# A change to a kernel

A Trainium2 kernel in Tile for eight cores. Each change is traced through the code before it is run; then its result is given, and at the end why.

## The inputs

From the reference program:

~~~python
D_MODEL = 2048
BATCH = 1
SEQ = 512
DEPTH = 1
CTX_LEN = 256
GRID_W = 64
ROPE_BASE = 10000.0
EPS = 1e-6
NEG = -1e30
BLOCK = 128
MLA_HEADS = 8
MLA_NOPE = 128
MLA_ROPE = 64
MLA_V = 128
MLA_Q_RANK = 512
MLA_KV_RANK = 512
MLA_WIDTH = MLA_HEADS * MLA_V
SWA_HEADS = 16
SWA_KV_HEADS = 4
SWA_GROUP = SWA_HEADS // SWA_KV_HEADS
SWA_HEAD_DIM = 64
SWA_WIDTH = SWA_HEADS * SWA_HEAD_DIM
SWA_KV_WIDTH = SWA_KV_HEADS * SWA_HEAD_DIM
WINDOW = 128
IN_SPLITS = (MLA_Q_RANK, MLA_KV_RANK, MLA_ROPE, MLA_WIDTH,
             SWA_WIDTH, SWA_KV_WIDTH, SWA_KV_WIDTH, SWA_WIDTH,
             D_MODEL, D_MODEL)
IN_WIDTH = 512 + 512 + 64 + 1024 + 1024 + 256 + 256 + 1024 + 2 * D_MODEL
kernel_name = "hybrid_mla_swa_sink_gated_dit_block"
_drawn_inputs = setup_float32
def setup_float32(seed: int = 0) -> dict:
    key = jax.random.key(0)
    ks = jax.random.split(key, 20)
    D = D_MODEL
    def nrm(k, shape, fan_in):
        return jax.random.normal(k, shape, jnp.float32) * (fan_in ** -0.5)
    return {
        "x": jax.random.normal(ks[0], (BATCH, SEQ, D), jnp.float32),
        "c": jax.random.normal(ks[1], (BATCH, D), jnp.float32),
        "ctx": jax.random.normal(ks[2], (BATCH, CTX_LEN, D), jnp.float32),
        "c_ctx": jax.random.normal(ks[3], (D,), jnp.float32),
        "w_ada": nrm(ks[4], (DEPTH, D, 3 * D), D),
        "b_ada": 0.02 * jax.random.normal(ks[5], (DEPTH, 3 * D), jnp.float32),
        "norm_g": 1.0 + 0.02 * jax.random.normal(ks[6], (DEPTH, D), jnp.float32),
        "w_in": nrm(ks[7], (DEPTH, D, IN_WIDTH), D),
        "b_in": 0.02 * jax.random.normal(ks[8], (DEPTH, IN_WIDTH), jnp.float32),
        "q_norm_g": 1.0 + 0.02 * jax.random.normal(ks[9], (DEPTH, MLA_Q_RANK), jnp.float32),
        "kv_norm_g": 1.0 + 0.02 * jax.random.normal(ks[10], (DEPTH, MLA_KV_RANK), jnp.float32),
        "w_uq": nrm(ks[11], (DEPTH, MLA_Q_RANK, MLA_HEADS * (MLA_NOPE + MLA_ROPE)), MLA_Q_RANK),
        "w_ukv": nrm(ks[12], (DEPTH, MLA_KV_RANK, MLA_HEADS * (MLA_NOPE + MLA_V)), MLA_KV_RANK),
        "sink": jax.random.normal(ks[13], (DEPTH, SWA_HEADS), jnp.float32),
        "w_branch_a": nrm(ks[14], (DEPTH, MLA_WIDTH, D), MLA_WIDTH),
        "w_branch_b": nrm(ks[15], (DEPTH, SWA_WIDTH, D), SWA_WIDTH),
        "w_out": nrm(ks[16], (DEPTH, D, D), D),
        "final_g": 1.0 + 0.02 * jax.random.normal(ks[17], (D,), jnp.float32),
    }
def setup_float32(seed=0):
    import zlib
    import numpy as np
    out = dict(_drawn_inputs(seed))
    spreads = {}
    factors = {'b_ada': 5.177,
     'norm_g': 8.0,
     'b_in': 7.587,
     'q_norm_g': 8.0,
     'kv_norm_g': 8.0,
     'sink': 8.0,
     'final_g': 2.826}
    for name, (base, spread) in spreads.items():
        noise = np.random.default_rng([zlib.crc32(name.encode()), seed]).standard_normal(out[name].shape)
        drawn = base * np.exp(spread * noise) if base else spread * noise
        out[name] = __import__('jax').numpy.asarray(drawn.astype(out[name].dtype))
    for name, factor in factors.items():
        out[name] = (out[name] * factor).astype(out[name].dtype)
    return out
def setup_inputs():
    return {k: jnp.asarray(v).astype(jnp.bfloat16) for k, v in setup_float32(0).items()}
~~~

## The kernel

This version passes the check below.

~~~python
import numpy as np
import ml_dtypes
from concourse import mybir, bass
ALL = ("core_a", "core_b", "hbm")
G = [list(range(8))]
bf = mybir.dt.bfloat16
hf = mybir.dt.float16
f32 = mybir.dt.float32
AF = mybir.ActivationFunctionType
OP = mybir.AluOpType
AX = mybir.AxisListType
EPS = 1e-6
NP, KV = 2048, 512
def input_shard_spec():
    return {
        "x": (None, None, ALL),
        "ctx": (None, None, ALL),
        "norm_g": (None, ALL),
        "w_uq": (None, None, ALL),
        "w_ukv": (None, None, ALL),
        "sink": (None, ALL),
        "w_branch_a": (None, None, ALL),
        "w_branch_b": (None, None, ALL),
        "w_out": (None, None, ALL),
        "final_g": (ALL,),
    }
def _tables():
    n = np.arange(16, dtype=np.float32)
    inv = (10000.0 ** (-n / 16)).astype(np.float32)
    s = np.arange(512)
    pos = [(s // 64).astype(np.float32), (s % 64).astype(np.float32)]
    cos = np.zeros((128, 512), np.float32)
    sin = np.zeros((128, 512), np.float32)
    perm = np.zeros((128, 128), np.float32)
    for d in range(128):
        e = d % 64
        ang = pos[e // 32] * inv[e % 16]
        cos[d], sin[d] = np.cos(ang), np.sin(ang)
        if e % 32 < 16:
            perm[d + 16, d] = -1.0
        else:
            perm[d - 16, d] = 1.0
    q = np.arange(128)[:, None]
    k = np.arange(128)[None, :]
    mprev = np.where(k >= q, 0.0, -1e30)
    mnext = np.where(k <= q, 0.0, -1e30)
    cb = np.concatenate([np.eye(128), perm, mprev, mnext], axis=1).astype(ml_dtypes.bfloat16)
    rows = [t[:64].T.reshape(4, 128, 64).transpose(1, 0, 2) for t in (cos, sin)]
    sgn = np.where(np.arange(64) % 32 < 16, -1.0, 1.0).astype(np.float32)
    mix = np.concatenate([cos[:64], sin[:64]], axis=0)
    first = np.concatenate([mix, rows[0].reshape(128, 256), (rows[1] * sgn).reshape(128, 256)], axis=1)
    return first.astype(np.float16), np.concatenate([cos, sin], axis=1).astype(np.float16), cb
def kernel(tc, ins, outs):
    nc = tc.nc
    out = outs[0]
    rt_np, cs_np, cb_np = _tables()
    rt_d = nc.inline_tensor(rt_np, name="rt_tab")
    cs_d = nc.inline_tensor(cs_np, name="cs_tab")
    cb_d = nc.inline_tensor(cb_np, name="cb_tab")
    pid = nc.sync.partition_id()
    pidv = nc.vector.partition_id()
    w_in, b_in, w_ada, b_ada = ins["w_in"], ins["b_in"], ins["w_ada"], ins["b_ada"]
    V, S, T, P = nc.vector, nc.scalar, nc.tensor, nc.gpsimd
    with (
        tc.sbuf_pool(name="sb", bufs=1) as sb,
        tc.sbuf_pool(name="wk", bufs=2) as wk,
        tc.psum_pool(name="pa", bufs=3) as pa,
        tc.psum_pool(name="ps", bufs=2) as psS,
        tc.psum_pool(name="pt", bufs=1) as pt,
        tc.manual_schedule(),
    ):
        xs = sb.tile([128, 6, 256], bf, name="xs")
        CT = sb.tile([32, 128], bf, name="CT")
        VA = sb.tile([8, 128], bf, name="VA")
        VT = sb.tile([16, 128], bf, name="VT")
        cb = sb.tile([128, 512], bf, name="cb")
        wad = [sb.tile([128, 16, 256], bf, tag="wad%d" % i, name="wad%d" % i) for i in range(3)]
        bB = sb.tile([128, 72], bf, name="bB")
        def ld_ada(s, k0, k1):
            nc.sync.dma_start(
                out=wad[s][:, k0:k1, :],
                in_=w_ada[0, k0 * 128:k1 * 128, bass.ds(pid * 256 + s * 2048, 256)].rearrange("(k p) c -> p k c", p=128))
        def ld_win(t, off, n):
            nc.sync.dma_start(out=t, in_=w_in[0, :, bass.ds(pid * n + off, n)].rearrange("(k p) c -> p k c", p=128))
        def vcol(row, src, n):
            nc.sync.dma_start(out=VT[row - 8:row - 8 + n, :], in_=src)
        ones = sb.tile([128, 128], bf, name="ones")
        mhalf = sb.tile([128, 12], f32, name="mhalf")
        V.memset(mhalf[:], -0.5)
        V.memset(ones[:], 1.0)
        warm = sb.tile([1, 4], f32, name="warm")
        nc.sync.dma_start(out=xs[:, 0:4, :], in_=ins["x"][0].rearrange("(t p) c -> p t c", p=128))
        nc.sync.dma_start(out=cb[:], in_=cb_d[:])
        nc.scalar.dma_start(out=xs[:, 4:6, :], in_=ins["ctx"][0].rearrange("(t p) c -> p t c", p=128))
        nc.scalar.dma_start(out=CT[0:16, :], in_=ins["c"][0].rearrange("(k p) -> k p", p=128))
        nc.scalar.dma_start(out=CT[16:32, :], in_=ins["c_ctx"][:].rearrange("(k p) -> k p", p=128))
        S.activation(warm[:], mhalf[0:1, 0:4], AF.Tanh)
        ld_ada(1, 0, 8)
        ld_ada(0, 0, 8)
        nc.sync.dma_start(out=VA[0:2, :], in_=ins["norm_g"][0].rearrange("(k p) -> k p", p=128))
        nc.sync.dma_start(
            out=VA[2:8, :], in_=b_ada[0].rearrange("(s c) -> s c", s=3)[:, bass.ds(pid * 256, 256)].rearrange("s (k p) -> s k p", p=128))
        identb, perm, mprev, mnext = (cb[:, i * 128:(i + 1) * 128] for i in range(4))
        idh = sb.tile([128, 128], hf, name="idh")
        ident = idh[:]
        wA = sb.tile([128, 16, 128], bf, name="wA")
        wB = sb.tile([128, 16, 72], bf, name="wB")
        wQ = sb.tile([128, 16, 128], bf, name="wQ", tag="wq0")
        wGA = sb.tile([128, 16, 128], bf, name="wGA", tag="wq1")
        wGB = sb.tile([128, 16, 128], bf, name="wGB", tag="wgb")
        wMA = sb.tile([128, 16, 256], bf, name="wMA")
        wMB = sb.tile([128, 16, 256], bf, name="wMB")
        cst = sb.tile([128, 1024], hf, name="cst")
        rtab = sb.tile([128, 1024], hf, name="rtab")
        mixT = rtab[:, 0:512]
        cosR, sinR = (rtab[:, a:a + 256].rearrange("p (t c) -> p t c", t=4) for a in (512, 768))
        cosT, sinT = cst[:, 0:512], cst[:, 512:1024]
        wuq = sb.tile([128, 4, 256], bf, name="wuq")
        wukv = sb.tile([128, 4, 256], bf, name="wukv")
        fgb = sb.tile([128, 256], bf, name="fgb")
        skb = sb.tile([128, 2], bf, name="skb")
        ssx = sb.tile([128, 6], f32, name="ssx")
        SX = sb.tile([128, 8, 6], f32, name="SX")
        hT = sb.tile([128, 6, 2, 128], hf, name="hT")
        H = sb.tile([128, 6, 8, 2, 128], hf, name="H")
        cg = sb.tile([128, 768], hf, name="cg")
        CGM = sb.tile([128, 8192], hf, name="CGM")
        CG1 = CGM[:, 0:4096].rearrange("p (r c) -> p r c", r=8)
        CG2 = CGM[:, 4096:6144].rearrange("p (r c) -> p r c", r=8)
        cs = sb.tile([128, 6], f32, name="cs")
        CS = sb.tile([128, 2, 8, 4], f32, name="CS")
        bkp = sb.tile([128, 6, 8], hf, name="bkp")
        BKP = sb.tile([128, 8, 6, 8], hf, name="BKP")
        bkv = sb.tile([128, 6, 64], hf, name="bkv")
        BKV = sb.tile([128, 8, 6, 64], hf, name="BKV")
        hb = sb.tile([128, 512], bf, name="hb")
        HB = sb.tile([128, 2, 8, 256], bf, name="HB")
        ha = sb.tile([128, 512], bf, name="ha")
        HA = sb.tile([128, 8, 512], bf, name="HA")
        mg = sb.tile([128, 4, 2, 128], bf, name="mg")
        MG = CGM[:].bitcast(bf).rearrange("p (h r i c) -> p h r i c", h=4, r=8, i=2)
        YGf = [t[:].rearrange(pat).bitcast(f32)[:, 0:8 * 131].rearrange("p (r c) -> p r c", r=8)
               for t, pat in ((wMA, "p k c -> p (k c)"), (wMB, "p k c -> p (k c)"), (wad[2], "p k c -> p (k c)"))]
        YGf += [t.rearrange("p r c -> p (r c)").bitcast(f32)[:, 0:8 * n].rearrange("p (r c) -> p r c", r=8) for t, n in ((HB[:, 0], 64), (HA[:], 67))]
        YG = [t.bitcast(bf) for t in YGf]
        YS = [t[:, :, 128:131] for t in YGf[0:3]] + [YGf[4][:, :, 64:67]]
        ygs = sb.tile([128, 2, 131], f32, name="ygs")
        shared = [wMA, wMB, wad[2], SX, H, CGM, CS, BKP, BKV, HB, HA]
        with tc.collective(replica_groups=G, shared_outs=[t[:] for t in shared], sems=24) as cc:
            sem_i = iter(cc.sems)
            def bcast(pairs, pats):
                sem = next(sem_i)
                inc = 0
                for (dst, src), pat in zip(pairs, pats):
                    inc += cc.remote_dma_broadcast_einops(dst, src, remote_sem=sem, repeat=pat, exact_deps=False)
                cc.wait_inc(sem, inc, acquire=[d for d, _ in pairs])
            def after_here(*tiles):
                for t in tiles:
                    P.memset(t, 0.0)
            for t in range(6):
                j = wk.tile([128, 256], bf, tag="junk%d" % (t in (3, 5)), bufs=1)
                if t in (3, 5):
                    S.activation(j[:], xs[:, t, :], AF.Square, accum_out=ssx[:, t:t + 1])
                else:
                    V.scalar_tensor_tensor(j[:], xs[:, t, :], 1.0, xs[:, t, :], OP.mult, OP.mult, accum_out=ssx[:, t:t + 1])
            bcast([(SX[:], ssx[:])], ["R p c -> S p R c"])
            after_here(wad[1][0:1, 8, 0:1])
            for k0, k1 in ((8, 14), (14, 16)):
                ld_ada(1, k0, k1)
                ld_ada(0, k0, k1)
            ld_win(wA[:], 0, 128)
            vcol(16, ins["q_norm_g"][0].rearrange("(k p) -> k p", p=128), 4)
            vcol(20, ins["kv_norm_g"][0].rearrange("(k p) -> k p", p=128), 4)
            vcol(8, b_in[0, bass.ds(pid * 128, 128)].rearrange("(k p) -> k p", p=128), 1)
            vcol(9, b_in[0, 1088:3136].rearrange("(s c) -> s c", s=2)[:, bass.ds(pid * 128, 128)], 2)
            vcol(11, b_in[0, bass.ds(pid * 128 + 3648, 128)].rearrange("(k p) -> k p", p=128), 1)
            vcol(12, b_in[0, 4672:8768].rearrange("(s c) -> s c", s=2)[:, bass.ds(pid * 256, 256)].rearrange("s (k p) -> s k p", p=128), 4)
            th = sb.tile([32, 128], f32, name="th")
            sc = sb.tile([32, 128], f32, name="sc")
            scb = sb.tile([32, 128], hf, name="scb")
            S.activation(th[:], CT[:], AF.Tanh, scale=0.5)
            V.tensor_copy(idh[:], identb)
            V.scalar_tensor_tensor(sc[:], th[:], 1.0, CT[:], OP.add, OP.mult)
            V.tensor_scalar(scb[:], sc[:], 0.5, None, OP.mult)
            tp = pt.tile([128, 1024], hf, tag="tr")
            tpb = tp[:, 64:128].bitcast(bf)
            T.transpose(tp[:, 0:32], scb[:], ident[0:32, 0:32])
            sT = sb.tile([128, 2, 16], hf, name="sT")
            V.tensor_copy(sT[:], tp[:, 0:32].rearrange("p (a k) -> p a k", a=2))
            def acc_tile(name):
                return pa.tile([128, 512], f32, tag="acc", bufs=2, name=name)
            def out_tile(name, dt=f32):
                return pa.tile([128, 2048 // (4 if dt == f32 else 2)], dt, tag="aO", bufs=1, name=name)
            xT = [psS.tile([128, 1024], f32, tag="S", name="xT%d" % i) for i in range(2)]
            ad = [pa.tile([128, 512], f32, tag="acc" if i < 2 else "aO", bufs=2 if i < 2 else 1, name="ad%d" % i) for i in range(3)]
            ad.append(pt.tile([128, 512], f32, tag="tr", name="ad3"))
            va = sb.tile([128, 8], f32, name="va")
            vt0 = sb.tile([128, 2], f32, name="vt0")
            tva = xT[0][:, 768:896].bitcast(bf)
            def ada(k0, k1):
                for k in range(k0, k1):
                    for s in range(2):
                        for i in range(2):
                            T.matmul(ad[2 * s + i][:, 0:2], lhsT=wad[s][:, k, i * 128:(i + 1) * 128], rhs=sT[:, :, k], start=(k == 0), stop=(k == 15))
            ada(0, 8)
            def warm_up(n):
                for _ in range(n):
                    T.matmul(xT[1][:, 768:1024], lhsT=identb, rhs=cb[:, 0:256], start=True, stop=True)
            warm_up(2)
            sxs = sb.tile([128, 6], f32, name="sxs")
            V.tensor_reduce(sxs[:], SX[:].rearrange("p r c -> p c r"), AX.X, OP.add)
            V.tensor_scalar(sxs[:], sxs[:], 1.0 / NP, EPS, OP.mult, OP.add)
            rsx = sb.tile([128, 6], f32, name="rsx")
            P.tensor_tensor(rsx[:], sxs[:], mhalf[:, 0:6], OP.pow)
            dg = sb.tile([128, 6, 128], hf, name="dg", tag="xn")
            for t in range(6):
                V.tensor_scalar(dg[:, t, :], ident, rsx[:, t:t + 1], None, OP.mult)
                for i in range(2):
                    T.matmul(xT[i][:, t * 128:(t + 1) * 128], lhsT=xs[:, t, i * 128:(i + 1) * 128], rhs=dg[:, t, :], start=True, stop=True)
            T.transpose(tva[:, 0:8], VA[:], identb[0:8, 0:8])
            V.tensor_copy(va[:], tva[:, 0:8])
            V.tensor_scalar(vt0[:], va[:, 4:6], 1.0, None, OP.add)
            ada(8, 16)
            Gs = sb.tile([128, 2, 2], f32, name="Gs")
            Sh = sb.tile([128, 2, 2], f32, name="Sh")
            for i in range(2):
                V.tensor_scalar(Gs[:, i, :], ad[2 + i][:, 0:2], vt0[:, i:i + 1], va[:, i:i + 1], OP.add, OP.mult)
                S.activation(Sh[:, i, :], ad[i][:, 0:2], AF.Identity, bias=va[:, 2 + i:3 + i])
            def ld_wMA(k0, k1):
                nc.sync.dma_start(
                    out=wMA[:, k0:k1, :],
                    in_=w_in[0, k0 * 128:k1 * 128, bass.ds(pid * 256 + 4672, 256)].rearrange("(k p) c -> p k c", p=128))
            for t0, t1 in ((0, 1), (1, 2), (2, 3), (3, 4), (4, 6)):
                a = 0 if t0 < 4 else 1
                if t0 == 4:
                    after_here(wMA[0:1, 4, 0:1])
                    ld_wMA(4, 8)
                    ld_wMA(8, 16)
                for i in range(2):
                    src = xT[i][:, t0 * 128:t1 * 128].rearrange("p (t c) -> p t c", c=128)
                    if i == 0:
                        V.tensor_scalar(hT[:, t0:t1, i, :], src, Gs[:, i, a:a + 1], Sh[:, i, a:a + 1], OP.mult, OP.add)
                    else:
                        S.activation(hT[:, t0:t1, i, :], src, AF.Identity, scale=Gs[:, i, a:a + 1], bias=Sh[:, i, a:a + 1])
                bcast([(H[:, t], hT[:, t]) for t in range(t0, t1)], ["R p i c -> S p R i c"] * (t1 - t0))
                if t0 == 0:
                    V.memset(wMA[0:1, 0, 0:1], 0.0)
                    ld_wMA(0, 4)
            after_here(wB[0:1, 0, 0:1])
            ld_win(wB[:, :, 0:64], 3136, 64)
            ld_win(wB[:, :, 64:72], 1024, 8)
            nc.sync.dma_start(out=bB[:, 0:64], in_=b_in[0:1, bass.ds(pid * 64 + 3136, 64)].to_broadcast([128, 64]))
            nc.sync.dma_start(out=bB[:, 64:72], in_=b_in[0:1, bass.ds(pid * 8 + 1024, 8)].to_broadcast([128, 8]))
            wps = acc_tile("wps")
            for _ in range(7):
                T.matmul(wps[:], lhsT=identb, rhs=cb[:], start=True, stop=True)
            tv = pt.tile([128, 1024], bf, tag="tr", name="tv")
            vt = sb.tile([128, 24], f32, name="vt")
            gown = sb.tile([128, 1], f32, name="gown")
            hm = sb.tile([128, 8], f32, name="hm")
            T.transpose(tv[:, 0:16], VT[:], identb[0:16, 0:16])
            V.tensor_copy(vt[:, 8:24], tv[:, 0:16])
            V.tensor_copy(gown[:], vt[:, bass.ds(pidv + 16, 1)])
            V.tensor_scalar(hm[:], vt[:, 8:16], 0.5, None, OP.mult)
            sq = sb.tile([128, 768], bf, name="sq")
            def lat_mm(t0, t1, ps):
                for k in range(16):
                    T.matmul(ps, lhsT=wA[:, k, :], rhs=H[:, t0:t1, k // 2, k % 2, :], start=(k == 0), stop=(k == 15))
                sl = slice(t0 * 128, t1 * 128)
                V.tensor_scalar(cg[:, sl], ps, vt[:, 8:9], gown[:], OP.add, OP.mult)
                S.activation(sq[:, sl], ps, AF.Square, bias=vt[:, 8:9])
            def lat_send(c0, c1):
                pss = pt.tile([128, 512], f32, tag="tr", name="pss")
                for t in range(c0, c1):
                    T.matmul(pss[:, t:t + 1], lhsT=sq[:, t * 128:(t + 1) * 128], rhs=ones[:, 0:1], start=True, stop=True)
                V.tensor_copy(cs[:, c0:c1], pss[:, c0:c1])
                gdst, h = (CG1, 0) if c0 == 0 else (CG2, 1)
                bcast([(gdst, cg[:, c0 * 128:c1 * 128]), (CS[:, h, :, 0:c1 - c0], cs[:, c0:c1])], ["R p c -> S p R c"] * 2)
            tm = sb.tile([128, 4, 512], bf, name="tm")
            def mgate(j, k0, k1, halves=(0, 1)):
                for k in range(k0, k1):
                    for h in halves:
                        T.matmul(pm[j][:, h * 512:h * 512 + 256], lhsT=wMA[:, k, j * 128:(j + 1) * 128], rhs=H[:, 2 * h:2 * h + 2, k // 2, k % 2, :],
                                 start=(k == 0), stop=(k == 15))
            def mgate_done(j):
                S.activation(tm[:, j, :].rearrange("p (h c) -> p h c", h=2), pm[j][:].rearrange("p (h c) -> p h c", h=2)[:, :, 0:256],
                             AF.Tanh, bias=hm[:, 4 + j:5 + j], scale=0.5)
            def kv_mm(t0, t1):
                for t in range(t0, t1):
                    o = psb[:, t * 72:(t + 1) * 72]
                    for k in range(16):
                        T.matmul(o, lhsT=H[:, t, k // 2, k % 2, :], rhs=wB[:, k, :], start=(k == 0), stop=(k == 15))
            pm = [psS.tile([128, 1024], f32, tag="S", name="pm%d" % j) for j in range(2)]
            def lat(t0, t1):
                pl = acc_tile("pl%d" % t0)
                lat_mm(t0, t1, pl[:, 0:(t1 - t0) * 128])
            lat(0, 1)
            lat(1, 2)
            mgate(0, 0, 4, (0,))
            lat(2, 3)
            mgate(1, 0, 4, (0,))
            lat(3, 4)
            mgate(0, 0, 4, (1,))
            lat_send(0, 4)
            after_here(wuq[0:1, 0, 0:1], wukv[0:1, 0, 0:1], rtab[0:1, 0:1])
            nc.sync.dma_start(out=wuq[:, :, 0:192], in_=ins["w_uq"][0].rearrange("(k p) c -> p k c", p=128))
            nc.sync.dma_start(out=wukv[:], in_=ins["w_ukv"][0].rearrange("(k p) c -> p k c", p=128))
            nc.sync.dma_start(out=rtab[:], in_=rt_d[:])
            mgate(1, 0, 4, (1,))
            mgate(0, 4, 8)
            mgate(1, 4, 8)
            mgate(0, 8, 12)
            psb = out_tile("psb")
            lat(4, 6)
            kv_mm(0, 6)
            bb = bB[:].unsqueeze(1).to_broadcast([128, 6, 72])
            pb6 = psb[:, 0:432].rearrange("p (t c) -> p t c", t=6)
            V.tensor_tensor(bkp[:], pb6[:, :, 64:72], bb[:, :, 64:72], OP.add)
            lat_send(4, 6)
            bcast([(BKP[:], bkp[:])], ["R p t c -> S p R t c"])
            V.tensor_tensor(bkv[:], pb6[:, :, 0:64], bb[:, :, 0:64], OP.add)
            bcast([(BKV[:], bkv[:])], ["R p t c -> S p R t c"])
            mgate(0, 12, 16)
            mgate_done(0)
            mgate(1, 8, 16)
            mgate_done(1)
            wbr = sb.tile([128, 16, 256], bf, tag="wad0", name="wbr")
            wbb, wba = wbr[:, 0:8, :], wbr[:, 8:16, :]
            wo = sb.tile([128, 16, 256], bf, tag="wad1", name="wo")
            after_here(wQ[0:1, 0, 0:1])
            ld_win(wQ[:], 2112, 128)
            ld_win(wGA[:], 1088, 128)
            nc.sync.dma_start(out=cst[:], in_=cs_d[:])
            nc.sync.dma_start(out=skb[:], in_=ins["sink"][0:1, :].to_broadcast([128, 2]))
            ld_win(wGB[:], 3648, 128)
            ld_ada(2, 0, 16)
            nc.sync.dma_start(out=wo[:], in_=ins["w_out"][0].rearrange("(k p) c -> p k c", p=128))
            ld_win(wMB[:], 6720, 256)
            nc.sync.dma_start(out=wba, in_=ins["w_branch_a"][0].rearrange("(k p) c -> p k c", p=128))
            nc.sync.dma_start(out=wbb, in_=ins["w_branch_b"][0].rearrange("(k p) c -> p k c", p=128))
            nc.sync.dma_start(out=fgb[:], in_=ins["final_g"][:].unsqueeze(0).to_broadcast([128, 256]))
            ga = sb.tile([128, 512], bf, name="ga")
            gb = sb.tile([128, 512], bf, name="gb")
            qraw = sb.tile([128, 512], hf, name="qraw")
            gbc = sb.tile([128, 256], hf, name="gbc")
            def ev_gate(g, col):
                def ev(ps):
                    t = wk.tile([128, 512], hf, tag="gt", name="gt")
                    z = wk.tile([128, 512], bf, tag="gz", name="gz")
                    S.activation(t[:], ps[:], AF.Tanh, bias=hm[:, col - 8:col - 7], scale=0.5)
                    S.activation(z[:], ps[:], AF.Identity, bias=hm[:, col - 8:col - 7], scale=0.5)
                    w = wk.tile([128, 512], f32, tag="gw", bufs=1, name="gw")
                    P.tensor_tensor(w[:], t[:], z[:], OP.mult)
                    P.tensor_tensor(g[:], w[:], z[:], OP.add)
                return ev
            def ev_q(ps):
                S.activation(qraw[:], ps[:], AF.Identity, bias=vt[:, 10:11])
            def ev_m(j):
                def ev(ps):
                    S.activation(tm[:, j, :], ps[:], AF.Tanh, bias=hm[:, 4 + j:5 + j], scale=0.5)
                return ev
            gT = sb.tile([128, 2], f32, name="gT")
            dgg = sb.tile([128, 2, 128], hf, name="dgg")
            def filler():
                for name, w, c0, ev in (("q", wQ, 0, ev_q), ("ga", wGA, 0, ev_gate(ga, 9)), ("gb", wGB, 0, ev_gate(gb, 11)),
                                        ("mb0", wMB, 0, ev_m(2)), ("mb1", wMB, 128, ev_m(3))):
                    ps = acc_tile("f" + name)
                    for k in range(16):
                        T.matmul(ps[:], lhsT=w[:, k, c0:c0 + 128], rhs=H[:, 0:4, k // 2, k % 2, :], start=(k == 0), stop=(k == 15))
                        if k < 15:
                            yield None
                    ev(ps)
                    yield name
            def out_gate():
                ps = pt.tile([128, 512], f32, tag="tr", name="pg")
                for i in range(2):
                    for k in range(16):
                        T.matmul(ps[:, i:i + 1], lhsT=wad[2][:, k, i * 128:(i + 1) * 128], rhs=sT[:, 0, k:k + 1], start=(k == 0), stop=(k == 15))
                for i in range(2):
                    V.tensor_scalar(gT[:, i:i + 1], ps[:, i:i + 1], va[:, 6 + i:7 + i], 0.5, OP.add, OP.mult)
                    V.tensor_scalar(dgg[:, i, :], ident, gT[:, i:i + 1], None, OP.mult)
            def gate_wo(ps):
                T.matmul(ps, lhsT=ones[:], rhs=dgg[:].rearrange("p i c -> p (i c)"), start=True, stop=True)
                yield
                V.tensor_copy(gbc[:], ps)
                for k in range(0, 16, 4):
                    P.tensor_tensor(wo[:, k:k + 4, :], wo[:, k:k + 4, :], gbc[:].unsqueeze(1).to_broadcast([128, 4, 256]), OP.mult)
                yield
            fgen = filler()
            done = set()
            def fill(n):
                for _ in range(n):
                    r = next(fgen, "end")
                    if r:
                        done.add(r)
            def fill_until(name):
                while name not in done and "end" not in done:
                    fill(1)
            def rope(dsts, raw):
                ps = acc_tile("rps")
                T.matmul(ps[:], lhsT=perm, rhs=raw, start=True, stop=True)
                t1 = wk.tile([128, 512], hf, tag="rope1", name="t1")
                t2 = wk.tile([128, 512], hf, tag="rope2", name="t2")
                V.tensor_tensor(t1[:], raw, cosT, OP.mult)
                V.tensor_tensor(t2[:], ps[:], sinT, OP.mult)
                for dst, a, b in dsts:
                    V.tensor_tensor(dst, t1[a:b, :], t2[a:b, :], OP.add)
            swap = [lambda ap, h=h: ap.rearrange("p t (b h c) -> p t b h c", b=2, h=2)[:, :, :, h, :] for h in range(2)]
            def rope_rows(dst, raw):
                t1 = wk.tile([128, 4, 64], hf, tag="rr1", bufs=1, name="rr1")
                t2 = wk.tile([128, 4, 64], hf, tag="rr2", bufs=1, name="rr2")
                V.tensor_tensor(t1[:], raw[:, 0:4, :], cosR, OP.mult)
                for h in range(2):
                    V.tensor_tensor(swap[h](t2[:]), swap[1 - h](raw[:, 0:4, :]), swap[h](sinR), OP.mult)
                for c in (0, 64):
                    V.tensor_tensor(dst[:, 0:4, c:c + 64], t1[:], t2[:], OP.add)
                    V.tensor_copy(dst[:, 4:6, c:c + 64], raw[:, 4:6, :])
            wr, wx = (wuq[:, :, c:c + 64].rearrange("p k (b h c) -> p k b h c", b=2, h=2) for c in (128, 192))
            V.tensor_scalar(wx[:, :, :, 0, :], wr[:, :, :, 1, :], -1.0, None, OP.mult)
            V.tensor_copy(wx[:, :, :, 1, :], wr[:, :, :, 0, :])
            css = sb.tile([128, 2, 6], f32, name="css")
            rc = sb.tile([128, 2, 6], f32, name="rc")
            for h, (c0, c1) in enumerate(((0, 4), (4, 6))):
                V.tensor_reduce(css[:, :, c0:c1], CS[:, h, :, 0:c1 - c0].rearrange("p (a r) c -> p a c r", a=2), AX.X, OP.add)
                V.tensor_scalar(css[:, :, c0:c1], css[:, :, c0:c1], 1.0 / KV, EPS, OP.mult, OP.add)
                P.tensor_tensor(rc[:, :, c0:c1], css[:, :, c0:c1], mhalf[:, 0:2 * (c1 - c0)].rearrange("p (a c) -> p a c", a=2), OP.pow)
            qsc = sb.tile([128, 4], f32, name="qsc")
            nqsc = sb.tile([128, 4], f32, name="nqsc")
            qn = sb.tile([128, 512], hf, name="qn")
            qr = sb.tile([128, 512], hf, name="qr")
            kv = sb.tile([128, 6, 256], hf, name="kv", tag="xn")
            kT = sb.tile([128, 768], hf, name="kT")
            kp = sb.tile([128, 6, 128], hf, name="kp")
            kraw = sb.tile([128, 6, 64], hf, name="kraw")
            kpT = sb.tile([128, 768], hf, name="kpT")
            def mla_kv(t0, t1):
                for t in range(t0, t1):
                    ps = acc_tile("kvp") if t % 2 else psS.tile([128, 512], f32, tag="S", name="kvp")
                    o = ps[:, 0:256]
                    src = CG1[:, :, t * 128:(t + 1) * 128] if t < 4 else CG2[:, :, (t - 4) * 128:(t - 3) * 128]
                    for k in range(4):
                        T.matmul(o, lhsT=src[:, 4 + k, :], rhs=wukv[:, k, :], start=(k == 0), stop=(k == 3))
                    if t % 2:
                        V.tensor_scalar(kv[:, t, :], o, rc[:, 1, t:t + 1], None, OP.mult)
                    else:
                        S.activation(kv[:, t, :], o, AF.Copy, scale=rc[:, 1, t:t + 1])
            V.tensor_copy(kraw[:].rearrange("p t (r c) -> p t r c", r=8), BKP[:].rearrange("p r t c -> p t r c"))
            rope_rows(kp, kraw)
            psq = acc_tile("psq")
            for k in range(4):
                T.matmul(psq[:], lhsT=wuq[:, k, 128:256], rhs=CG1[:, k, :], start=(k == 0), stop=(k == 3))
            V.tensor_tensor(qr[:], psq[:], mixT, OP.mult)
            psn = acc_tile("psn")
            for k in range(4):
                T.matmul(psn[:], lhsT=wuq[:, k, 0:128], rhs=CG1[:, k, :], start=(k == 0), stop=(k == 3))
            S.copy(qn[:], psn[:])
            tp = pt.tile([128, 1024], hf, tag="tr")
            for t in range(6):
                T.transpose(tp[:, t * 128:(t + 1) * 128], kp[:, t, :], ident)
            S.copy(kpT[:], tp[:, 0:768])
            mla_kv(0, 2)
            V.tensor_scalar(qsc[:], rc[:, 0, 0:4], 192.0 ** -0.5, None, OP.mult)
            V.tensor_scalar(nqsc[:], qsc[:], -1.0, None, OP.mult)
            mla_kv(2, 4)
            mla_kv(4, 6)
            tp = pt.tile([128, 1024], hf, tag="tr")
            fill(4)
            for t in range(6):
                T.transpose(tp[:, t * 128:(t + 1) * 128], kv[:, t, 0:128], ident)
            V.tensor_copy(kT[:, 0:384], tp[:, 0:384])
            S.copy(kT[:, 384:768], tp[:, 384:768])
            fill(4)
            def flip(p, n, eng, side=None):
                tp = pt.tile([128, 1024], hf, tag="tr", name="tp")
                for j in range(n // 128):
                    T.transpose(tp[:, j * 128:(j + 1) * 128], p[:, j * 128:(j + 1) * 128], ident)
                if side:
                    more = side(tp[:, 512:1024])
                    next(more)
                pT = wk.tile([128, 768], hf, tag="pT", bufs=3, name="pT")
                if eng is S:
                    S.copy(pT[:, 0:n], tp[:, 0:n])
                else:
                    V.tensor_copy(pT[:, 0:n], tp[:, 0:n])
                if side:
                    next(more)
                return pT
            Oa = sb.tile([128, 512], hf, name="Oa")
            Ob = sb.tile([128, 512], hf, name="Ob")
            acc = {}
            def mla_scores(b):
                Sp = psS.tile([128, 1024], f32, tag="S", name="Sp")
                bs = slice(b * 128, (b + 1) * 128)
                for c0, c1 in ((0, 512), (512, 768)):
                    T.matmul(Sp[:, c0:c1], lhsT=qn[:, bs], rhs=kT[:, c0:c1], start=True, stop=False)
                    T.matmul(Sp[:, c0:c1], lhsT=qr[:, bs], rhs=kpT[:, c0:c1], start=False, stop=True)
                st = wk.tile([128, 4], f32, tag="st", bufs=6, name="st")
                V.tensor_reduce(st[:, 0:1], Sp[:, 0:768], AX.X, OP.max)
                V.tensor_scalar(st[:, 1:2], st[:, 0:1], nqsc[:, b:b + 1], None, OP.mult)
                p = wk.tile([128, 768], hf, tag="p", bufs=3, name="p")
                S.activation(p[:], Sp[:, 0:768], AF.Exp, bias=st[:, 1:2], scale=qsc[:, b:b + 1], accum_out=st[:, 2:3])
                return p, 768, st
            def mla_values(b, pT, st):
                if b == 0:
                    acc["a"] = out_tile("mlo")
                po = acc["a"]
                bs = slice(b * 128, (b + 1) * 128)
                for t in range(6):
                    T.matmul(po[:, bs], lhsT=pT[:, t * 128:(t + 1) * 128], rhs=kv[:, t, 128:256], start=(t == 0), stop=(t == 5))
                V.reciprocal(st[:, 3:4], st[:, 2:3])
                V.tensor_scalar(Oa[:, bs], po[:, bs], st[:, 3:4], None, OP.mult)
            def win_tiles(b):
                return [t for t in (b - 1, b, b + 1) if 0 <= t < 4]
            def swa_scores(b, h):
                tiles = win_tiles(b)
                nw = len(tiles) * 128
                n = nw + 256
                Sp = psS.tile([128, 1024], f32, tag="S", name="Sw")
                q_ = qs[:, h, b * 128:(b + 1) * 128]
                T.matmul(Sp[:, 0:nw], lhsT=q_, rhs=ksT[:, tiles[0] * 128:tiles[0] * 128 + nw], start=True, stop=False)
                for mt, m in ((b - 1, mprev), (b + 1, mnext)):
                    if mt in tiles:
                        o = (mt - tiles[0]) * 128
                        last = mt == b + 1 or b == 3
                        T.matmul(Sp[:, o:o + 128], lhsT=identb, rhs=m, start=False, stop=last)
                if nw == 256:
                    T.matmul(Sp[:, 256:512], lhsT=q_, rhs=ksT[:, 512:768], start=True, stop=True)
                else:
                    T.matmul(Sp[:, 384:512], lhsT=q_, rhs=ksT[:, 512:640], start=True, stop=True)
                    T.matmul(Sp[:, 512:640], lhsT=q_, rhs=ksT[:, 640:768], start=True, stop=True)
                T.matmul(Sp[:, n:n + 1], lhsT=ones[:], rhs=skc[:, h:h + 1], start=True, stop=True)
                st = wk.tile([128, 4], f32, tag="st", bufs=6, name="st")
                V.tensor_reduce(st[:, 0:1], Sp[:, 0:n + 1], AX.X, OP.max)
                V.tensor_scalar(st[:, 1:2], st[:, 0:1], -0.125, None, OP.mult)
                p = wk.tile([128, 768], hf, tag="p", bufs=3, name="pw")
                S.activation(p[:, 0:n + 1], Sp[:, 0:n + 1], AF.Exp, bias=st[:, 1:2], scale=0.125, accum_out=st[:, 2:3])
                return p, n, st
            def swa_values(b, h, pT, st):
                if (b, h) == (0, 0):
                    acc["b"] = out_tile("swo")
                sl = slice(b * 128 + h * 64, b * 128 + (h + 1) * 64)
                o = acc["b"][:, sl]
                vt_ = win_tiles(b) + [4, 5]
                for j, t in enumerate(vt_):
                    T.matmul(o, lhsT=pT[:, j * 128:(j + 1) * 128], rhs=vS[:, t, :], start=(j == 0), stop=(j == len(vt_) - 1))
                V.reciprocal(st[:, 3:4], st[:, 2:3])
                S.activation(Ob[:, sl], o, AF.Copy, scale=st[:, 3:4])
            def heads_out(O, g, dst, tp, b0, b1):
                for b in range(b0, b1):
                    T.transpose(tp[:, (b - b0) * 128:(b - b0 + 1) * 128], O[:, b * 128:(b + 1) * 128], ident)
                yield
                bs = slice(b0 * 128, b1 * 128)
                V.tensor_tensor(dst[:, bs], tp[:, 0:(b1 - b0) * 128], g[:, bs], OP.mult)
                yield
            def swa_out(tp, h):
                yield from heads_out(Ob, gb, hb, tp, 2 * h, 2 * h + 2)
            def send_hb(h):
                bcast([(HB[:, h], hb[:, h * 256:(h + 1) * 256])], ["R p c -> S p R c"])
            grp = pidv // 2
            kk = sb.tile([128, 6, 128], hf, name="kk")
            vS = sb.tile([128, 6, 64], hf, name="vS")
            qs = sb.tile([128, 2, 512], hf, name="qs")
            P.memset(qs[64:128, 0, :], 0.0)
            P.memset(qs[0:64, 1, :], 0.0)
            skc = sb.tile([128, 2], bf, name="skc")
            ksT = sb.tile([128, 768], hf, name="ksT")
            def step_0():
                V.memset(skc[:], 0.0)
                V.tensor_scalar(skc[0:1, :], skb[0:1, :], 8.0, None, OP.mult)
                rope_rows(kk, BKV[:, bass.ds(grp, 1), :, :].squeeze(1))
                V.tensor_copy(vS[:], BKV[:, bass.ds(grp + 4, 1), :, :].squeeze(1))
            def step_1():
                tp = pt.tile([128, 1024], hf, tag="tr", name="tkk")
                for t in range(6):
                    T.transpose(tp[:, t * 128:(t + 1) * 128], kk[:, t, :], ident)
                S.copy(ksT[:], tp[:, 0:768])
            def step_3():
                fill_until("q")
                rope([(qs[0:64, 0, :], 0, 64), (qs[64:128, 1, :], 64, 128)], qraw[:])
            def step_7():
                fill_until("ga")
                for _ in heads_out(Oa, ga, ha, out_tile("to", hf), 0, 4):
                    pass
                bcast([(HA[:], ha[:])], ["R p c -> S p R c"])
            units = [(mla_scores, mla_values, (b,)) for b in range(4)]
            units += [(swa_scores, swa_values, (b, h)) for b in range(4) for h in range(2)]
            extra = {0: step_0, 1: step_1, 2: step_3, 7: step_7}
            early = {5: out_gate}
            sides = {5: lambda tp: gate_wo(tp.bitcast(f32)), 10: lambda tp: swa_out(tp, 0)}
            sc_, fl_ = {}, {}
            for u in range(len(units) + 3):
                if u < len(units):
                    sc_[u] = units[u][0](*units[u][2])
                if u in early:
                    early[u]()
                n = 3 if u < 5 else 2
                fill(n)
                if u in extra:
                    extra[u]()
                fill(n)
                if 0 <= u - 2 < len(units):
                    fl_[u - 2] = flip(*sc_[u - 2][0:2], S if u - 2 < 2 else V, sides.get(u - 2))
                    if u - 2 == 10:
                        send_hb(0)
                if 0 <= u - 3 < len(units):
                    units[u - 3][1](*units[u - 3][2], fl_[u - 3], sc_[u - 3][2])
            fill(2)
            for _ in swa_out(out_tile("to", hf), 1):
                pass
            send_hb(1)
            fill_until("mb1")
            u_ = sb.tile([128, 2, 512], f32, name="u_")
            for ct in range(2):
                pA = acc_tile("pA")
                for k in range(8):
                    T.matmul(pA[:], lhsT=wba[:, k, ct * 128:(ct + 1) * 128], rhs=HA[:, k, :], start=(k == 0), stop=(k == 7))
                V.scalar_tensor_tensor(u_[:, ct, :], tm[:, ct, :], 1.0, pA[:], OP.add, OP.mult)
            for t in YS[2:]:
                V.memset(t, EPS / 8)
            V.memset(ygs[:, :, 130:131], EPS / 8)
            for qd in range(4):
                qs_ = slice(qd * 128, (qd + 1) * 128)
                pB = out_tile("pB") if qd % 3 == 0 else acc_tile("pB")
                for ct in range(2):
                    for k in range(8):
                        T.matmul(pB[:, ct * 128:(ct + 1) * 128], lhsT=wbb[:, k, ct * 128:(ct + 1) * 128], rhs=HB[:, qd // 2, k, qd % 2 * 128:qd % 2 * 128 + 128],
                                 start=(k == 0), stop=(k == 7))
                w_ = wk.tile([128, 2, 128], f32, tag="mw", name="mw")
                V.scalar_tensor_tensor(w_[:], tm[:, 2:4, qs_], 1.0, pB[:, 0:256].rearrange("p (i c) -> p i c", i=2), OP.add, OP.mult)
                V.tensor_tensor(mg[:, qd], w_[:], u_[:, :, qs_], OP.add)
                bcast([(MG[:, qd], mg[:, qd])], ["R p i c -> S p R i c"])
            fill_until("end")
            S.activation(warm[:], mhalf[0:1, 0:4], AF.Sqrt, scale=-1.0)
            def to_root(*bufs):
                sems = [next(sem_i) for _ in bufs]
                for arm in tc.SwitchCoreId([mybir.EngineType.Pool]):
                    for b, sem in zip(bufs, sems) if arm.logical % 8 else ():
                        inc = cc.remote_dma_broadcast_einops(b, b[:, 0], remote_sem=sem, repeat="R p c -> S p R c", exact_deps=False)
                        assert inc == 16
                for b, sem in zip(bufs, sems):
                    cc.wait_inc(sem, 14, acquire=[b])
            f = sb.tile([128, 4, 4], f32, name="f")
            def rstd(rt):
                V.tensor_reduce(f[:, rt, 0:1], YS[rt], AX.XY, OP.add)
                S.activation(f[:, rt, 1:2], f[:, rt, 0:1], AF.Sqrt)
                V.reciprocal(f[:, rt, 2:3], f[:, rt, 1:2])
            def finish(rt):
                o = sb.tile([128, 8, 256], bf, tag=("wq0", "wq1", "wad0", "wgb")[rt], name="o%d" % rt)
                if rt < 3:
                    V.tensor_scalar(o[:, 0:6, :], YG[rt][:, 0:6, 0:256], f[:, rt, 2:3], None, OP.mult)
                    S.activation(o[:, 6:8, :], YG[rt][:, 6:8, 0:256], AF.Copy, scale=f[:, rt, 2:3])
                else:
                    V.tensor_scalar(o[:, :, 0:128], YG[3][:], f[:, rt, 2:3], None, OP.mult)
                    V.tensor_scalar(o[:, 4:8, 128:256], YG[4][:, 4:8, 0:128], f[:, rt, 2:3], None, OP.mult)
                    S.activation(o[:, 0:4, 128:256], YG[4][:, 0:4, 0:128], AF.Copy, scale=f[:, rt, 2:3])
                with tc.If(pid == 0):
                    nc.sync.dma_start(out=out[0, rt * 128:(rt + 1) * 128, :], in_=o[:].rearrange("p r c -> p (r c)"))
            for rt in range(4):
                for h in range(2):
                    pO = psS.tile([128, 512], f32, tag="S", name="pO") if h else acc_tile("pO")
                    o_, cols = pO[:, 0:128], slice(h * 128, (h + 1) * 128)
                    last = rt == 3
                    if last:
                        T.matmul(o_, lhsT=identb, rhs=xs[:, rt, cols], start=True, stop=False)
                    for k in range(16):
                        T.matmul(o_, lhsT=MG[:, rt, k // 2, k % 2, :], rhs=wo[:, k, cols], start=(k == 0 and not last), stop=(k == 15))
                    if not last:
                        y = wk.tile([128, 128], f32, tag="y%d" % h, bufs=2, name="y")
                        V.tensor_tensor(y[:], o_, xs[:, rt, cols], OP.add)
                        o_ = y[:]
                    if last and h == 0:
                        rstd(1)
                    j = wk.tile([128, 128], bf, tag="junk%d" % h, bufs=1, name="j")
                    own = ygs[:, rt, :] if rt < 2 else YGf[rt + (h if last else 0)][:, 0, :]
                    ssq = ygs[:, rt, 128:131] if rt < 2 else YS[rt][:, 0, :]
                    S.activation(j[:], o_, AF.Square, scale=NP ** -0.5, accum_out=ssq[:, h:h + 1])
                    V.tensor_tensor(own.bitcast(bf)[:, 0:128] if last else own.bitcast(bf)[:, cols], o_, fgb[:, cols], OP.mult)
                    if last and h == 0:
                        finish(1)
                    if rt == 2 and h == 0:
                        rstd(0)
                if rt < 2:
                    bcast([(YGf[rt], ygs[:, rt])], ["R p c -> S p R c"])
                if rt == 2:
                    finish(0)
            to_root(*YGf[2:])
            for rt in range(2, 4):
                rstd(rt)
                finish(rt)
~~~

## The check

Each version is built for the chip and then run in the instruction-level simulator with its race detector on. The run must end, and the outputs must be finite and agree with the reference within bounds. A version can fail by a data race, a semaphore race, a deadlock, NaN or inf, wrong values, a read of memory that it has not written, or a refusal by the build. The simulator fills memory that was never written with NaN and refuses most reads of bytes that still belong to an earlier tile. Tile gives a tile its slot at its first write; tiles of one tag take their slots in the order in which the code first writes them, while other ready work may be reordered; a deadlock over slots is found when the kernel is built.

## Change 1, to the kernel above

~~~diff
--- before.py
+++ after.py
@@ -139,14 +139,14 @@
         HA = sb.tile([128, 8, 512], bf, name="HA")
         mg = sb.tile([128, 4, 2, 128], bf, name="mg")
         MG = CGM[:].bitcast(bf).rearrange("p (h r i c) -> p h r i c", h=4, r=8, i=2)
-        YGf = [t[:].rearrange(pat).bitcast(f32)[:, 0:8 * 131].rearrange("p (r c) -> p r c", r=8)
-               for t, pat in ((wMA, "p k c -> p (k c)"), (wMB, "p k c -> p (k c)"), (wad[2], "p k c -> p (k c)"))]
-        YGf += [t.rearrange("p r c -> p (r c)").bitcast(f32)[:, 0:8 * n].rearrange("p (r c) -> p r c", r=8) for t, n in ((HB[:, 0], 64), (HA[:], 67))]
-        YG = [t.bitcast(bf) for t in YGf]
-        YS = [t[:, :, 128:131] for t in YGf[0:3]] + [YGf[4][:, :, 64:67]]
+        CA = 192
+        YGa, YGb = ([t[:].rearrange(pat).bitcast(f32)[:, o:o + 8 * n].rearrange("p (r c) -> p r c", r=8)
+                     for t, pat in ((wMA, "p k c -> p (k c)"), (wMB, "p k c -> p (k c)"), (wad[2], "p k c -> p (k c)"), (H, "p t r i c -> p (t r i c)"))]
+                    for o, n in ((0, CA // 2), (4 * CA, (256 - CA) // 2 + 3)))
+        YS = [t[:, :, (256 - CA) // 2:] for t in YGb]
         ygs = sb.tile([128, 2, 131], f32, name="ygs")
         shared = [wMA, wMB, wad[2], SX, H, CGM, CS, BKP, BKV, HB, HA]
-        with tc.collective(replica_groups=G, shared_outs=[t[:] for t in shared], sems=24) as cc:
+        with tc.collective(replica_groups=G, shared_outs=[t[:] for t in shared], sems=30) as cc:
             sem_i = iter(cc.sems)
             def bcast(pairs, pats):
                 sem = next(sem_i)
@@ -610,17 +610,19 @@
             send_hb(1)
             fill_until("mb1")
             u_ = sb.tile([128, 2, 512], f32, name="u_")
-            for ct in range(2):
-                pA = acc_tile("pA")
-                for k in range(8):
-                    T.matmul(pA[:], lhsT=wba[:, k, ct * 128:(ct + 1) * 128], rhs=HA[:, k, :], start=(k == 0), stop=(k == 7))
-                V.scalar_tensor_tensor(u_[:, ct, :], tm[:, ct, :], 1.0, pA[:], OP.add, OP.mult)
             for t in YS[2:]:
                 V.memset(t, EPS / 8)
             V.memset(ygs[:, :, 130:131], EPS / 8)
-            for qd in range(4):
+            def branch_a(h):
+                rows = slice(h * 256, (h + 1) * 256)
+                pA = acc_tile("pA")
+                for ct in range(2):
+                    for k in range(8):
+                        T.matmul(pA[:, ct * 256:(ct + 1) * 256], lhsT=wba[:, k, ct * 128:(ct + 1) * 128], rhs=HA[:, k, rows], start=(k == 0), stop=(k == 7))
+                V.scalar_tensor_tensor(u_[:, :, rows], tm[:, 0:2, rows], 1.0, pA[:].rearrange("p (i c) -> p i c", i=2), OP.add, OP.mult)
+            def merge(qd):
                 qs_ = slice(qd * 128, (qd + 1) * 128)
-                pB = out_tile("pB") if qd % 3 == 0 else acc_tile("pB")
+                pB = psS.tile([128, 512], f32, tag="S", name="pB") if qd == 1 else out_tile("pB")
                 for ct in range(2):
                     for k in range(8):
                         T.matmul(pB[:, ct * 128:(ct + 1) * 128], lhsT=wbb[:, k, ct * 128:(ct + 1) * 128], rhs=HB[:, qd // 2, k, qd % 2 * 128:qd % 2 * 128 + 128],
@@ -629,8 +631,27 @@
                 V.scalar_tensor_tensor(w_[:], tm[:, 2:4, qs_], 1.0, pB[:, 0:256].rearrange("p (i c) -> p i c", i=2), OP.add, OP.mult)
                 V.tensor_tensor(mg[:, qd], w_[:], u_[:, :, qs_], OP.add)
                 bcast([(MG[:, qd], mg[:, qd])], ["R p i c -> S p R i c"])
-            fill_until("end")
             S.activation(warm[:], mhalf[0:1, 0:4], AF.Sqrt, scale=-1.0)
+            def project(rt, last):
+                for h, (c0, c1) in enumerate(((0, CA), (CA, 256))):
+                    n, cols = c1 - c0, slice(c0, c1)
+                    pO = psS.tile([128, 512], f32, tag="S", name="pO") if h else acc_tile("pO")
+                    o_ = pO[:, 0:n]
+                    if last:
+                        T.matmul(o_, lhsT=identb, rhs=xs[:, rt, cols], start=True, stop=False)
+                    for k in range(16):
+                        T.matmul(o_, lhsT=MG[:, rt, k // 2, k % 2, :], rhs=wo[:, k, cols], start=(k == 0 and not last), stop=(k == 15))
+                    if not last:
+                        y = wk.tile([128, n], f32, tag="y%d" % h, bufs=2, name="y")
+                        V.tensor_tensor(y[:], o_, xs[:, rt, cols], OP.add)
+                        o_ = y[:]
+                    own, ssq = ((ygs[:, rt, 0:CA // 2], ygs[:, rt, CA // 2:128]), ygs[:, rt, 128:131]) if rt < 2 else ((YGa[rt][:, 0], YGb[rt][:, 0]), YS[rt][:, 0])
+                    j = wk.tile([128, n], bf, tag="junk%d" % h, bufs=1, name="j")
+                    S.activation(j[:], o_, AF.Square, scale=NP ** -0.5, accum_out=ssq[:, h:h + 1])
+                    V.tensor_tensor(own[h].bitcast(bf)[:, 0:n], o_, fgb[:, cols], OP.mult)
+                    if rt < 2:
+                        bcast([((YGa, YGb)[h][rt], ygs[:, rt, 0:CA // 2] if h == 0 else ygs[:, rt, CA // 2:131])], ["R p c -> S p R c"])
+                    yield
             def to_root(*bufs):
                 sems = [next(sem_i) for _ in bufs]
                 for arm in tc.SwitchCoreId([mybir.EngineType.Pool]):
@@ -646,44 +667,36 @@
                 V.reciprocal(f[:, rt, 2:3], f[:, rt, 1:2])
             def finish(rt):
                 o = sb.tile([128, 8, 256], bf, tag=("wq0", "wq1", "wad0", "wgb")[rt], name="o%d" % rt)
-                if rt < 3:
-                    V.tensor_scalar(o[:, 0:6, :], YG[rt][:, 0:6, 0:256], f[:, rt, 2:3], None, OP.mult)
-                    S.activation(o[:, 6:8, :], YG[rt][:, 6:8, 0:256], AF.Copy, scale=f[:, rt, 2:3])
-                else:
-                    V.tensor_scalar(o[:, :, 0:128], YG[3][:], f[:, rt, 2:3], None, OP.mult)
-                    V.tensor_scalar(o[:, 4:8, 128:256], YG[4][:, 4:8, 0:128], f[:, rt, 2:3], None, OP.mult)
-                    S.activation(o[:, 0:4, 128:256], YG[4][:, 0:4, 0:128], AF.Copy, scale=f[:, rt, 2:3])
+                parts = ((0, 3), (3, 8)) if rt == 3 else ((0, 8),)
+                for r0, r1 in parts:
+                    V.tensor_scalar(o[:, r0:r1, 0:CA], YGa[rt][:, r0:r1].bitcast(bf), f[:, rt, 2:3], None, OP.mult)
+                    S.activation(o[:, r0:r1, CA:256], YGb[rt][:, r0:r1].bitcast(bf)[:, :, 0:256 - CA], AF.Copy, scale=f[:, rt, 2:3])
                 with tc.If(pid == 0):
-                    nc.sync.dma_start(out=out[0, rt * 128:(rt + 1) * 128, :], in_=o[:].rearrange("p r c -> p (r c)"))
-            for rt in range(4):
-                for h in range(2):
-                    pO = psS.tile([128, 512], f32, tag="S", name="pO") if h else acc_tile("pO")
-                    o_, cols = pO[:, 0:128], slice(h * 128, (h + 1) * 128)
-                    last = rt == 3
-                    if last:
-                        T.matmul(o_, lhsT=identb, rhs=xs[:, rt, cols], start=True, stop=False)
-                    for k in range(16):
-                        T.matmul(o_, lhsT=MG[:, rt, k // 2, k % 2, :], rhs=wo[:, k, cols], start=(k == 0 and not last), stop=(k == 15))
-                    if not last:
-                        y = wk.tile([128, 128], f32, tag="y%d" % h, bufs=2, name="y")
-                        V.tensor_tensor(y[:], o_, xs[:, rt, cols], OP.add)
-                        o_ = y[:]
-                    if last and h == 0:
-                        rstd(1)
-                    j = wk.tile([128, 128], bf, tag="junk%d" % h, bufs=1, name="j")
-                    own = ygs[:, rt, :] if rt < 2 else YGf[rt + (h if last else 0)][:, 0, :]
-                    ssq = ygs[:, rt, 128:131] if rt < 2 else YS[rt][:, 0, :]
-                    S.activation(j[:], o_, AF.Square, scale=NP ** -0.5, accum_out=ssq[:, h:h + 1])
-                    V.tensor_tensor(own.bitcast(bf)[:, 0:128] if last else own.bitcast(bf)[:, cols], o_, fgb[:, cols], OP.mult)
-                    if last and h == 0:
-                        finish(1)
-                    if rt == 2 and h == 0:
-                        rstd(0)
-                if rt < 2:
-                    bcast([(YGf[rt], ygs[:, rt])], ["R p c -> S p R c"])
-                if rt == 2:
-                    finish(0)
-            to_root(*YGf[2:])
+                    for r0, r1 in parts:
+                        nc.sync.dma_start(out=out[0, rt * 128:(rt + 1) * 128, r0 * 256:r1 * 256], in_=o[:, r0:r1, :].rearrange("p r c -> p (r c)"))
+            branch_a(0)
+            merge(0)
+            merge(1)
+            branch_a(1)
+            merge(2)
+            for _ in project(0, False):
+                pass
+            merge(3)
+            rstd(0)
+            for _ in project(1, False):
+                pass
+            finish(0)
+            y2, y3 = project(2, False), project(3, True)
+            next(y2)
+            rstd(1)
+            next(y2)
+            to_root(YGa[2], YGb[2])
+            finish(1)
+            next(y3)
+            rstd(2)
+            next(y3)
+            to_root(YGa[3], YGb[3])
             for rt in range(2, 4):
-                rstd(rt)
+                if rt == 3:
+                    rstd(rt)
                 finish(rt)
~~~

### Trace

1. Hunks in diff order.
 - Landing views: `YGf`/`YG` give way to `YGa` (offset 0, 8 rows of 96 f32) and `YGb` (offset 768, 8 rows of 35 f32) over wMA, wMB, wad[2] and H. HA and HB are no longer landing buffers. `YS` becomes `YGb[...][:, :, 32:]`.
 - `sems=24` becomes 30.
 - The pA loop becomes `branch_a(h)` by row half, and the qd loop becomes `merge(qd)`. pB uses tag S for qd 1, otherwise aO. `fill_until("end")` goes.
 - `project` is a generator with a 192/64 column split. It broadcasts each half for rt 0 and 1.
 - `finish` is rewritten; rt 3 uses two row parts and two output DMAs.
 - The tail is reordered, with `to_root` called once for rt 2 and once for rt 3.

2. View sizes. 768 + 8·35 = 1048 f32, or 4192 bytes. wMA, wMB and wad[2] hold 16·256 bf16, which is 2048 f32. H holds 6·8·2·128 = 12288 fp16, which is 6144 f32. All fit. YGa covers 0..767 and YGb starts at 768, so they do not overlap. H is defined above these lines and is in `shared`. No use of `YGf` or `YG` survives in the new tail.

3. Semaphores. Does `next(sem_i)` run out? SX 1, H 5 (6), lat_send 2 (8), BKP and BKV (10), HA (11), HB 2 (13), MG 4 (17), project(0) and project(1) two each (21), `to_root` 2 + 2 (25). 25 is below 30. Each `bcast` call and each `to_root` buffer draws a fresh one, so no wait can be met by the increments of another. Every core draws in the same program order.

4. Does a peer's row land in wMA while this core still reads wMA? X sends `YGa[0]` after project(0), which reads `MG[:, 0]` from every core Y. Y's `mg[:, 0]` needs `u_`, built from `tm[:, 0:2]`, whose tanh follows all wMA matmuls. It also needs `tm[:, 2:4]`, which come from mb0 and mb1 and so follow the wMB matmuls. That merge(3) has not yet run does not matter, since merge(3) reads wbr, HB, tm and u_. Ordered.

5. H as a landing buffer is the new case. Its last readers are the filler matmuls `rhs=H[:, 0:4, ...]` for q, ga, gb, mb0 and mb1. `fill_until("mb1")` makes sure that all of them are issued before the tail. The Trainium skill says that matmuls start and complete in program order, so the end of mb1 covers the earlier ones. The rt 3 send from X needs Y's `MG[:, 3]`, hence Y's `tm[:, 3]`, hence Y's mb1 complete. Removing `fill_until("end")` loses only the generator's exhaustion, because nothing follows mb1 in `filler`. The suspected overwrite closes on `V.scalar_tensor_tensor(w_[:], tm[:, 2:4, qs_], ...)`.

6. The memset of `YS[2:]` now writes wad[2] and H. Locally it follows out_gate's and the filler's reads, and Tile orders a write after reads. Can it erase a peer's sums? It is written on Vector before branch_a(0) and all merges, and Vector is strict FIFO by the Trainium skill. A peer's rt 2 or rt 3 row needs this core's later MG[2] or MG[3], computed on Vector after the memset. It cannot erase them.

7. MG overlays CGM. merge(0) sends after branch_a(0), which needs every core's HA. A peer's HA follows its MLA values, which follow its CG1 and CG2 reads. project(0) reads `MG[:, 0]`, CGM columns 0..2047, while merge(3) writes 6144..8191. Disjoint.

8. branch_a numbers. h=0 has rows 0:256: pA columns 0:256 for ct 0, then 256:512 for ct 1, in one bank. The ct 0 group ends before ct 1's start flag clears bits; clearing does not touch data, and no ct 0 matmul follows. Vector reads pA as [128,2,256] with tm and u_ of the same shape; there is one PSUM input. merge(0) and merge(1) use rows 0..255, and merge(2) and merge(3) use 256..511 after branch_a(1). HB[:, 0] serves qd 0 and 1, HB[:, 1] serves qd 2 and 3; both were broadcast earlier.

9. PSUM slots. aO (one buffer) holds "to", then pB 0, 2 and 3. Each predecessor's reader is an earlier Vector instruction. acc (two) takes pA0, pA1, then pO: pO of project(0) waits on branch_a(0)'s Vector read, already ahead. S (two) takes pB1 and then the pO of h=1. In the interleaving `next(y2)`, `next(y2)`, `next(y3)`, `next(y3)`, acc and S alternate with no tile held across a later need. No slot cycle appears.

10. project(0), h=0: pO is 192 columns within a bank; y is [128,192]; `own` is ygs[:, 0, 0:96], bitcast to 192 bf16. The sum goes to column 128. The h=0 broadcast sends 96 f32 into rows of 96. For h=1: 64 columns, ygs 96:128, sum in 129, then ygs 96:131 (35 f32) into rows of 35. Column 130 holds the memset. The h=0 source excludes the sum columns, so S writing column 129 does not meet it. project(1) repeats this at ygs row 1. For project(3), identb·xs starts the group and k=0 continues it.

11. to_root. `b[:, 0]` is the row just written. For rt 2 the first next writes YGa[2][:, 0] and sum 0, the second writes YGb[2][:, 0] and sum 1, and then the sends come. Core 0 does not send, so row 0 is nobody's remote destination while it is the source. Seven senders at 2 each give the 14 awaited, on a semaphore per buffer. Every core reaches the rt 2 sends without needing anything from rt 3, so splitting it adds no cross-core cycle.

12. Reads of received rows. rstd(0) follows both project(0) broadcasts; rstd(1) follows project(1); rstd(2) follows `to_root(YGa[2], YGb[2])`; rstd(3) runs in the final loop. The `if rt == 3` avoids only a second rstd(2). `acquire=[d ...]` covers YGa and YGb. Each YS sums two squares plus EPS/8 over eight rows, so the mean and EPS are right. No wait lies between an engine and a producer queued behind it: rstd(0)'s Vector wait needs only peers' project(0) sends, issued before theirs.

13. finish. YGa slices bitcast to 192 bf16 go to o[..., 0:192]; YGb gives 70 bf16, of which 0:64 go to 192:256. Parts (0,3) and (3,8) cover all eight rows, and the DMA columns 0:768 and 768:2048 match them. The o tags: wQ, wGA and wGB were last read by the filler; wad0 (wbr) last by merge(3), ahead of finish(2). All reads precede.

14. Scratch and tables. y0 grows by 256 bytes in each of two buffers and y1 shrinks by 256, net zero; the junk tags already hold 256 bf16. The Sqrt warm-up now precedes project, after the last Tanh in the fillers; the activations after it are Square, Copy and Sqrt. Operand types match the engines: Vector and Scalar read PSUM, Pool touches none.

15. Weighing. No fault is found. The riskiest access is the remote rt 3 write into H, closed by the dependence of every `mg[:, 3]` on mb1's tanh. What remains is how the builder treats 30 collective semaphores and a second `SwitchCoreId`, which the printed lines do not show. The forecast is that the version passes.

Verdict before the run: it passes the check (chance of passing: 84 in 100).

### Result

The version passed the check.

## Why change 1 passed

A near version failed with a data race:

~~~text
concourse.bass_interp.WorkerRaceCondition: Worker process crashed during simulation: 1 (exit code 1), 2 (exit code 1), 3 (exit code 1), 4 (exit code 1), 5 (exit code 1), 6 (exit code 1)
Worker 1 raised bass_rust.RaceCondition: Multi-core race on wad2_122: prior op issued by core 0, current op issued by core 5 (detected on core 0)
WRITE(wad2_122) without proper synchronization with prior op READ(wad2_122) which is core 0 DVE instruction #166, but this WRITE is only synchronized with core 0 DVE instructions through #156.
[cut]
~~~

From that version to this one:

~~~diff
--- before.py
+++ after.py
@@ -691,9 +691,10 @@
             rstd(1)
             next(y2)
+            to_root(YGa[2], YGb[2])
             finish(1)
             next(y3)
             rstd(2)
             next(y3)
-            to_root(YGa[2], YGb[2], YGa[3], YGb[3])
+            to_root(YGa[3], YGb[3])
             for rt in range(2, 4):
                 if rt == 3:
~~~

The tightest place is `rstd(2)`. Its `V.tensor_reduce` reads `YS[2]`, a view of `wad[2]` that holds rows pushed by the seven other cores. In this version `to_root(YGa[2], YGb[2])` stands earlier in the tail, with `finish(1)` and `next(y3)` between it and `rstd(2)`.

A `cc.wait_inc` as called in `to_root` by itself holds no engine. Later accesses to the buffers in `acquire=[b]` wait for the 14. The reduce comes later in program order, so it waits. The order comes from the code.

The near version called `to_root` for all four buffers after the second `next(y3)`, so `rstd(2)` read `wad[2]` before any wait on those rows was declared. Its message fits: a write issued by core 5 against core 0's DVE read #166, on `wad2_122`, ordered only through #156. The message does not name the source line. The read is the reduce in `rstd(2)`, because the only other Vector read of `wad[2]`'s landed rows, in `finish(2)`, follows `to_root` in both versions.

The kernel before the change was protected by `to_root(*YGf[2:])` standing before the loop that calls `rstd(2)`.

The trace in hindsight. The forecast was right. Step 12 decided it: "rstd(2) follows `to_root(YGa[2], YGb[2])`" is the order that the near version lacked. The `acquire=[d ...]` quoted there belongs to `bcast`; the one that holds for `rstd(2)` is `acquire=[b]` in `to_root`.

The recount agrees: 25 semaphores, 1048 f32 per landing area, 14 awaited.

Step 15 named the rt 3 write into H as riskiest, while the near failure lay at `rstd(2)`.

The pass settles, for the checker, its doubts about 30 semaphores and a second `SwitchCoreId`. A chip run is not run.

To carry over. When a tail that reads rows pushed by other cores is reordered, check for each such read that the `wait_inc` naming its buffer in `acquire=` stands earlier in program order, since only later accesses wait.
